# A change to a kernel

A Trainium2 kernel in raw Bass. Each change is traced through the code before it is run; then its result is given, and at the end why.

## The inputs

From the reference program:

~~~python
D_MODEL = 1024
BATCH = 1
SEQ = 256
DEPTH = 2
ROPE_THETA = 10000.0
NORM_EPS = 1e-6
NEG_INF = -1e30
TINY = 1e-30
D_FF = 2816
Q_BLOCK = 128
MLA_HEADS = 8
MLA_NOPE = 64
MLA_ROPE = 32
MLA_V = 64
MLA_Q_LORA = 256
MLA_KV_LORA = 128
GLA_HEADS = 4
GLA_DK = 64
GLA_DV = 128
GLA_GATE_RANK = 16
GLA_GATE_TAU = 16.0
GLA_CHUNK = 64
NSA_HEADS = 16
NSA_KV_GROUPS = 4
NSA_HEAD_DIM = 64
NSA_CMP_LEN = 32
NSA_CMP_STRIDE = 16
NSA_CMP_HIDDEN = 128
NSA_SEL_LEN = 64
NSA_TOP_N = 16
NSA_WINDOW = 512
NSA_Q_BLOCK = 64
NSA_FORCE_SCORE = 1e4
HY_SPLITS = (MLA_Q_LORA, MLA_KV_LORA, MLA_ROPE, GLA_HEADS * GLA_DK, GLA_HEADS * GLA_DK,
             GLA_HEADS * GLA_DV, GLA_GATE_RANK, GLA_HEADS * GLA_DV)
HY_IN = sum(HY_SPLITS)
HY_OUT = MLA_HEADS * MLA_V + GLA_HEADS * GLA_DV
NSA_KV_WIDTH = NSA_KV_GROUPS * NSA_HEAD_DIM
NSA_SPLITS = (NSA_HEADS * NSA_HEAD_DIM,) + (NSA_KV_WIDTH,) * 6 + (NSA_HEADS * 3,)
NSA_IN = sum(NSA_SPLITS)
NSA_OUT = NSA_HEADS * NSA_HEAD_DIM
H_NA = 4
def setup_inputs(seed=0):
    out = dict(first_inputs(seed))
    for name, value in second_inputs(seed + 1).items():
        if name != "x":
            out[name + "_2"] = value
    return out
def setup_inputs(seed=0):
    import zlib
    import numpy as np
    out = dict(_drawn_inputs(seed))
    spreads = {}
    factors = {'mla_q_norm': 8.0,
     'mla_kv_norm': 5.238,
     'gla_out_norm': 5.513,
     'nsa_pos_k': 8.0,
     'q_norm_g_2': 5.713,
     'k_norm_g_2': 5.696,
     'norm2_g_2': 3.517,
     'conv_b_2': 5.088,
     'rpb_2': 4.168}
    for name, (base, spread) in spreads.items():
        noise = np.random.default_rng([zlib.crc32(name.encode()), seed]).standard_normal(out[name].shape)
        drawn = base * np.exp(spread * noise) if base else spread * noise
        out[name] = jnp.asarray(drawn.astype(out[name].dtype))
    for name, factor in factors.items():
        out[name] = (out[name] * factor).astype(out[name].dtype)
    return out
~~~

## The kernel

This version passes the check below. Parts that the changes do not touch are left out, as marked.

~~~python
from contextlib import ExitStack
import numpy as np
import concourse.bass as bass
from concourse import mybir
F32 = mybir.dt.float32
F32R = mybir.dt.float32r
BF16 = mybir.dt.bfloat16
I32 = mybir.dt.int32
ALU = mybir.AluOpType
ACT = mybir.ActivationFunctionType
X_AXIS = mybir.AxisListType.X
P = 128
S = 256
NT = S // P
D = 1024
KD = D // P
# ... lines 17 to 21 left out
UNIT = 2048
S_BANKS = (0, 1, 6, 7)
T_BANKS = (2, 3)
NRAW = 3
NSPLIT = 3
HY_W = dict(cq=256, ckv=128, kr=32, gq=256, gk=256, gv=512, ga=16, gr=512)
HY_ORDER = ("gq", "gk", "ckv", "kr", "ga", "cq", "gv", "gr")
HY_GQ, HY_GK, HY_CKV, HY_KR, HY_GA, HY_CQ, HY_GV, HY_GR = (sum(HY_W[m] for m in HY_ORDER[:i]) for i in range(8))
HY_IN = sum(HY_W.values())
MLA_H, MLA_NOPE, MLA_ROPE, MLA_QK = 8, 64, 32, 96
GLA_H, GLA_DV, GLA_C, GLA_R = 4, 128, 64, 16
# ... lines 33 to 35 left out
NS_IN = sum(NS_W.values())
# ... lines 37 to 48 left out
SEC_KINDS = ((QC, 8, 0, 1, 384), (QD, 12, 8, 4, 384), (QA, 8, 20, 7, 256))
SEC_S, SEC_T, SEC_O = (4, 5), 6, 7
# ... lines 51 to 58 stand in the diff
FFN_NORM = [0, 2, 3, 5, 7, 9]
N_PAR = 26
OUT_UNITS = 4
_at, U = 0, {}
# ... lines 63 to 66 left out
    U[_name] = _at
    _at += _n
N_UNITS = _at
# ... lines 70 to 78 stand in the diff
                                       for n in (FT_GROUPS, FT_A, FT_D))
PROJ0 = {"hy": 0, "nsa": 8, "sec0": 19, "sec1": 29}
# ... lines 81 to 106 left out
        lo, hi = C[name]
# ... lines 108 to 137 left out
        one = tables(t, 500000.0, 16)[f]
# ... lines 139 to 142 left out
def build(nc, stream, consts, gains, conv, x, positions, pos_rows, cmp_w1, cmp_w2, final_gain, gla_gain,
          gla_a2, gla_ba, q_gain2, k_gain2, rpb2, out):
    ctx = ExitStack()
    with ctx:
        def sb(name, shape, dt=F32):
            return ctx.enter_context(nc.sbuf_tensor(name, shape, dt))
        def sem(name):
            return ctx.enter_context(nc.semaphore(name))
        bank = [ctx.enter_context(nc.psum_tensor(f"bank{i}", [P, 512], F32)) for i in range(8)]
        raw = sb("raw", [P, NRAW, UNIT])
        w_hi = sb("w_hi", [P, NSPLIT, UNIT], F32R)
        w_lo = sb("w_lo", [P, NSPLIT, UNIT], F32R)
        X = sb("X", [P, NT, D])
        xt_hi = sb("xt_hi", [P, KD, S], F32R)
        xt_lo = sb("xt_lo", [P, KD, S], F32R)
        proj = sb("proj", [P, NT, NS_IN])
        work = sb("work", [P, 2 * 2048])
        QT = sb("QT", [P, 16 * S])
        KT = sb("KT", [P, 12 * S])
        O = sb("O", [P, NT, D])
        prob = sb("prob", [P, 2048])
# ... lines 164 to 183 left out
        rsin = sb("rsin", [P, 3, 48])
        rcos = sb("rcos", [P, 3, 48])
        neg_half = sb("neg_half", [P, 56])
        ss = sb("ss", [P, 56])
        ms = sb("ms", [P, 56])
        rstd = sb("rstd", [P, 56])
        x_rstd = sb("x_rstd", [P, 11, NT])
# ... lines 191 to 196 left out
        sums = sb("sums", [P, 4, 2])
# ... lines 198 to 202 left out
        def const(name):
            return cst[:, C[name][0]:C[name][1]]
# ... lines 205 to 211 left out
        qk = QT[:, :].rearrange("p (h s) -> p h s", s=S)
        raw_in = [sem(f"raw_in{i}") for i in range(NRAW)]
        hi_done, lo_done = sem("hi_done"), sem("lo_done")
        hi_half, lo_half = sem("hi_half"), sem("lo_half")
        unit_used = sem("unit_used")
# ... lines 217 to 223 left out
        xt_ps, xth, xtl = sem("xt_ps"), sem("xth"), sem("xtl")
        actg_done, mul_done, hh_done, hl_done = sem("actg_done"), sem("mul_done"), sem("hh_done"), sem("hl_done")
        cv_mid, cv_left, cv_done = sem("cv_mid"), sem("cv_left"), sem("cv_done")
        fc_in, fg_done = sem("fc_in"), sem("fg_done")
        pj_evac = sem("pj_evac")
        ft_ready_d, ft_ready_p = sem("ft_ready_d"), sem("ft_ready_p")
        ft_ps, ft_a, ft_d = sem("ft_ps"), sem("ft_a"), sem("ft_d")
        s_done, nm_done, exp_done, t_done = sem("s_done"), sem("nm_done"), sem("exp_done"), sem("t_done")
        pt_evac, pv_done = sem("pt_evac"), sem("pv_done")
        p_scaled = sem("p_scaled")
# ... lines 234 to 241 stand in the diff
                "o", "ms", "rs", "sr", "ot", "sq"))
        c_w, c_dup, c_tp, c_m, c_h, c_b, c_hid, c_kc, c_kr, c_kt, c_kcT, c_s, c_sc, c_e, c_p, c_pt, c_pe, \
            c_gate, c_gt = (sem("c_" + n) for n in (
                "w", "dup", "tp", "m", "h", "b", "hid", "kc", "kr", "kt", "kcT", "s", "sc", "e", "p", "pt", "pe",
                "gate", "gt"))
        b_in = sem("b_in")
        e_sq, e_ms, e_rs, e_m, e_mr = (sem("e_" + n) for n in ("sq", "ms", "rs", "m", "mr"))
        o_part, o_added = sem("o_part"), sem("o_added")
# ... lines 250 to 258 left out
        def ffn_steps(eng, f, triple, aside=None):
# ... lines 260 to 273 left out
            return ccol[:, l, n, c:c + 1] if i is None else ccol[:, l, n, bass.ds(c, 1)]
# ... lines 275 to 281 stand in the diff
            c = (NS_VS, NS_VW)[br] + g * 64
# ... lines 283 to 306 left out
        o_sq = work[:, 1024:2048].rearrange("p (a s) -> p a s", s=S)
        def kind_of(place):
# ... lines 309 to 317 stand in the diff
            if stage == "nsa":
                return [([(lambda t, c=c: proj[:, t, c:c + P]) for c in NSA_TILES[2 * g:2 * g + 2]], P,
# ... lines 320 to 329 left out
        def nsa_keys(ps, g):
            lo, hi = 8 + 4 * (g - 4), 9 + 4 * (g - 4)
            return [(qk[r, k:k + 3:2, :], ps[rows, :].rearrange("p (h s) -> p h s", h=2))
                    for k, rows in ((lo, LOW), (hi, HIGH)) for r in (LOW, HIGH)]
        def gqa_keys_low(ps):
            return [(qk[LOW, 13:15, :], ps[LOW, S:2 * S].unsqueeze(1).to_broadcast([64, 2, S])),
                    (qk[LOW, 15, :], ps[HIGH, S:2 * S])]
        def gqa_keys_high(ps):
# ... lines 338 to 344 stand in the diff
            return 0.125 if stage == "nsa" and g < NS_H // 4 else 1.0
# ... lines 346 to 358 left out
        gla_kd, gla_za, gla_ln, gla_la, gla_kdt = (KT[:, i * 512:(i + 1) * 512] for i in range(5))
# ... lines 360 to 365 stand in the diff
        m_k = work[:, 2048:2048 + 1280].rearrange("p (g s) -> p g s", g=5)
        m_v = work[:, 0:1280].rearrange("p (g s) -> p g s", g=5)
# ... lines 368 to 384 left out
        def rope_heads(eng, lnk, view, off, half, cos_t, sin_t, tmp):
            n = view.shape[1]
            x1 = view[:, :, off:off + half]
            x2 = view[:, :, off + half:off + 2 * half]
            cos = cos_t.unsqueeze(1).to_broadcast([P, n, half])
            sin = sin_t.unsqueeze(1).to_broadcast([P, n, half])
            t1 = tmp[:, 0:n * half].rearrange("p (h d) -> p h d", h=n)
            t2 = tmp[:, n * half:2 * n * half].rearrange("p (h d) -> p h d", h=n)
            rotate(eng, lnk, x1, x2, cos, sin, t1, t2)
# ... lines 394 to 467 left out
        def _(pe):
# ... lines 469 to 480 left out
            def row_of_rstd(f):
                if f == 0:
                    pe.wait_ge(const_ready, 1)
                pe.wait_ge(diag_done, f + 1)
# ... lines 485 to 491 stand in the diff
                    dst = out_bank[:, t * 256:t * 256 + width]
                    for k in range(KD):
                        if first_turn is not None and t == 0:
                            pe.wait_ge(xtl, 8 * first_turn + k + 1)
                        tok = slice(t * P, (t + 1) * P)
                        cols = slice(k * 256, k * 256 + width)
# ... lines 498 to 504 stand in the diff
                for k in range(KD):
                    cols = slice(k * 256, k * 256 + 48)
# ... lines 507 to 509 left out
                ins.then_inc(unit_used, 1)
            def project(stage, u0, blocks, turn, after=None):
                p0 = PROJ0[stage]
                for c, width in enumerate(blocks):
                    if c >= 4:
                        pe.wait_ge(pj_evac, p0 + c - 3)
                    if stage == "nsa" and c == G_BLOCK:
                        gates(u0 + c, bank[c % 4][0:48, 0:S])
# ... lines 518 to 523 stand in the diff
            def mix_out(m):
                u0 = U[f"mix{m}"]
                turn = TURN[f"m{m}"]
                for c in range(OUT_UNITS):
                    u = u0 + c
                    pe.wait_ge(lo_done, u + 1)
                    sl = u % 3
# ... lines 531 to 597 left out
            def feature_major(stage, lo=0, hi=None):
                a0, d0 = FT_A0[stage], FT_D0[stage]
                for g, (srcs, rows, _) in list(enumerate(ft_groups(stage)))[lo:hi]:
                    before = ft_before(stage, g)
                    if before is not None:
                        if before % 2 == 0:
                            pe.wait_ge(ft_a, a0 + before // 2 + 1)
                        else:
                            pe.wait_ge(ft_d, d0 + before // 2 + 1)
                    for n, src in enumerate(srcs):
# ... lines 608 to 614 stand in the diff
                        return
# ... lines 616 to 639 left out
                def values(m):
                    if m < 0:
# ... lines 642 to 647 stand in the diff
                    ob = bank[4 + pair % 2]
                    if stage == "nsa" and br == 0:
# ... lines 650 to 663 left out
                                          stop=last).then_inc(pv_done, 1)
# ... lines 665 to 670 stand in the diff
            def sec_mixer(l):
# ... lines 672 to 869 left out
            def hybrid_step(c):
# ... lines 871 to 881 left out
                if c == 4:
                    pe.wait_ge(g_ev, 2)
                    for t in range(NT):
                        ins = pe.matmul(bank[7][:, t * 256:(t + 1) * 256], gla_aT[0:GLA_R + 1, t * P:(t + 1) * P],
# ... lines 886 to 898 stand in the diff
                        for t in range(NT):
                            ins = pe.transpose(bank[4][:, (a * 2 + t) * P:(a * 2 + t + 1) * P],
                                               proj[:, t, HY_CQ + a * P:HY_CQ + (a + 1) * P], ident)
                    ins.then_inc(mla_tp, 1)
# ... lines 903 to 908 stand in the diff
                    for t in range(NT):
                        for h in range(GLA_H):
# ... lines 911 to 916 left out
                    for t in range(NT):
                        for a in range(2):
# ... lines 919 to 929 stand in the diff
                            cols = slice(k * 768 + c0, k * 768 + c0 + n)
                            o = bank[UQ_BANKS[t][c0 // 512]][:, 0:n]
# ... lines 932 to 942 stand in the diff
                    for a in range(2):
                        ins = pe.matmul(bank[GLA_KV_BANKS[c]][:, a * 256:(a + 1) * 256],
# ... lines 945 to 952 stand in the diff
                st = gla_st.rearrange("p (a c v) -> p a c v", a=2, c=4)
                for t in range(NT):
# ... lines 955 to 961 stand in the diff
                        cs = [c for c in (2 * t, 2 * t + 1) if c > 0]
# ... lines 963 to 983 stand in the diff
                        for t in range(NT):
                            c = 512 + (2 * b + kk) * P
# ... lines 986 to 998 stand in the diff
# ... lines 999 to 1057 left out
            norm(0)
# ... lines 1059 to 1064 stand in the diff
            norm(2)
# ... lines 1066 to 1070 left out
            pe.wait_ge(pj_evac, PROJ0["nsa"] + len(NSA_BLOCKS))
            wait_ft("nsa")
# ... lines 1073 to 1082 left out
        def _(act):
# ... lines 1084 to 1088 left out
            def split(u, i=None):
                if u >= N_UNITS:
                    return
                sl = u % NSPLIT
# ... lines 1093 to 1099 stand in the diff
                    if r:
# ... lines 1101 to 1103 left out
                    act.activation(squared[:, t, half], X[:, t, half], ACT.Square,
                                   accum_out=ss[:, q:q + 1]).then_inc(sq_done, 1)
# ... lines 1106 to 1129 left out
            def project(stage, u0, blocks, after=None, before=None):
                for c, width in enumerate(blocks):
                    if before:
                        before(c)
                    split(u0 + c + NSPLIT)
                    act.wait_ge(unit_used, u0 + c + 1)
                    if stage == "nsa" and c == G_BLOCK:
                        act.activation(gate_t, bank[c % 4][0:48, 0:S], ACT.Copy).then_inc(pj_evac, 1)
                        continue
                    r, at = {"hy": 1, "nsa": 4}[stage], sum(blocks[:c])
                    if c == 0:
                        act.wait_ge(rstd_done, r + 1)
                    for t in range(NT):
                        ins = act.activation(proj[:, t, at:at + width], bank[c % 4][:, t * 256:t * 256 + width], ACT.Copy,
                                             scale=x_rstd[:, r, t:t + 1])
                    ins.then_inc(pj_evac, 1)
                    if after:
                        after(c)
# ... lines 1148 to 1306 left out
            def feature_major(stage, lo=0, hi=None):
                g0 = FT_G0[stage]
                for g, (srcs, rows, dst) in list(enumerate(ft_groups(stage)))[lo:hi]:
                    if g % 2:
# ... lines 1311 to 1320 stand in the diff
                        ins.then_inc(ft_a, 1)
# ... lines 1322 to 1328 stand in the diff
                    act.wait_ge(nm_done, j0 + i + 1)
                    if i >= 4:
                        act.wait_ge(t_done, j0 + i - 3)
                    for qt in range(NT):
                        n = ncols(job, qt)
                        act.activation(p_of(i, qt, 0, n), bank[S_BANKS[i % 4]][:, qt * S:qt * S + n], ACT.Exp,
                                       bias=negmax[:, i % 4, qt:qt + 1],
                                       accum_out=sums[:, i % 4, qt:qt + 1]).then_inc(exp_done, 1)
                def evac(i):
                    act.wait_ge(t_done, j0 + i + 1)
                    if i >= 2:
                        act.wait_ge(pv_done, j0 + i - 1)
                    n = P * len(pt_blocks(jobs[i]))
                    act.activation(pts_of(i, 0, n), bank[T_BANKS[i % 2]][:, 0:n], ACT.Copy).then_inc(pt_evac, 1)
                for m in range(n_duos(stage) + 2):
# ... lines 1344 to 1349 stand in the diff
                    pair_out(stage, pair_done(stage, m - 2))
            def hybrid_step(c):
                if c == 3:
                    act.wait_ge(g_tp, 1)
                    act.activation(gla_q, bank[4][:, :], ACT.Copy, scale=0.125).then_inc(g_ev, 1)
                    act.wait_ge(g_tp, 3)
                    act.wait_ge(g_evd, 1)
                    act.activation(gla_aT[0:GLA_R, :], bank[6][0:GLA_R, 0:S], ACT.Copy).then_inc(g_ev, 1)
# ... lines 1358 to 1403 left out
            def pair_out(stage, pair):
# ... lines 1405 to 1407 left out
                act.activation(xt_hi[:, pair + (4 if stage == "mla" else 0), :], bank[4 + pair % 2][:, 0:S],
                               ACT.Copy).then_inc(xth, 1)
# ... lines 1410 to 1412 left out
            act.wait_ge(rope_arg, 1)
# ... lines 1414 to 1449 stand in the diff
            norm(3)
# ... lines 1451 to 1463 left out
        def _(dve):
# ... lines 1465 to 1469 left out
            def split(u, i=None):
                if u >= N_UNITS:
# ... lines 1472 to 1479 stand in the diff
                dve.wait_ge(sq_done, 4 * r + 4)
                link(dve.tensor_scalar(ms[:, 0:NT], ss[:, 0:4:2], 1.0 / D, EPS, ALU.mult, ALU.add))
# ... lines 1482 to 1521 left out
            def project(u0, blocks, after=None, before=None):
                for c in range(len(blocks)):
                    if before:
                        before(c)
                    split(u0 + c + NSPLIT)
                    if after:
                        after(c)
# ... lines 1529 to 1733 left out
            def feature_major(stage, lo=0, hi=None):
                g0 = FT_G0[stage]
                for g, (srcs, rows, dst) in list(enumerate(ft_groups(stage)))[lo:hi]:
                    if g % 2 == 0:
                        continue
                    dve.wait_ge(ft_ps, g0 + g + 1)
                    if stage == "nsa" and g == 5:
                        for to, src in nsa_keys(bank[ft_bank(stage, g)], g):
                            ins = dve.tensor_copy(to, src)
                        ins.then_inc(ft_d, 1)
# ... lines 1744 to 1750 stand in the diff
                        return
# ... lines 1752 to 1764 left out
                def scale(i):
# ... lines 1766 to 1776 left out
                            ins = dve.tensor_scalar(v, v, rsum[:, i % 4, qt:qt + 1], None, ALU.mult)
# ... lines 1778 to 1786 stand in the diff
                for m in (n_duos(stage) - 2, n_duos(stage) - 1):
                    lo_part(pair_done(stage, m))
            def hybrid_step(c):
                if c == 2:
                    dve.wait_ge(pj_evac, 1)
# ... lines 1792 to 1808 left out
                if c == 6:
# ... lines 1810 to 1817 left out
                    dve.tensor_tensor(chunks(gla_d), b4, last, ALU.subtract).then_inc(g_d, 1)
# ... lines 1819 to 1822 left out
                    for half in range(2):
                        dst = qz[:, :, half:4:2, half * 64:half * 64 + 64]
# ... lines 1825 to 1831 stand in the diff
                        ins = dve.tensor_tensor(gla_am[:, e * 512:(e + 1) * 512].rearrange("p (h i) -> p h i", h=4),
                                                bank[4 + e][:, :].rearrange("p (h i) -> p h i", h=4), tri, ALU.mult)
                    ins.then_inc(g_am, 1)
            def nsa_step(c):
                p0 = PROJ0["nsa"]
                if c == 1:
                    dve.wait_ge(pj_evac, p0 + 1)
# ... lines 1839 to 1927 left out
            dve.tensor_copy(na_mask_b[:, :], const("na_mask"))
# ... lines 1929 to 1935 stand in the diff
# ... lines 1936 to 1938 left out
                for a in range(2):
                    for hh in range(2):
                        r = slice(64 * hh, 64 * hh + 64)
                        kv = bank[GLA_KV_BANKS[c]][r, a * 256 + hh * P:a * 256 + (hh + 1) * P]
                        if c == 0:
                            ins = dve.tensor_copy(st[r, a, 1, :], kv)
                        else:
# ... lines 1946 to 1976 stand in the diff
            norm(3)
# ... lines 1978 to 1994 left out
        def _(pool):
# ... lines 1996 to 2019 left out
            pool.wait_ge(pj_evac, 3)
            pool.wait_ge(rope_tab, 2)
            for t in range(NT):
                v = proj[:, t, HY_KR:HY_KR + 32].rearrange("p (h d) -> p h d", h=1)
# ... lines 2024 to 2035 stand in the diff
                    for k in range(KD):
                        pool.dma_start(f_col[:, k:k + 1], final_gain[k * P:(k + 1) * P].unsqueeze(1)).then_inc(fc_in, 16)
# ... lines 2038 to 2041 left out
            pool.wait_ge(pj_evac, p0 + 2)
# ... lines 2043 to 2081 left out
        u0 = U[f"ffn{f}"]
# ... lines 2083 to 2087 left out
    def project(u0, w, blocks):
        for c, n in enumerate(blocks):
            columns(u0 + c, w, sum(blocks[:c]), n)
    def reorder(w, widths, order):
        at = dict(zip(widths, np.cumsum([0] + list(widths.values()))))
# ... lines 2093 to 2128 left out
def kernel(**inputs):
# ... lines 2130 to 2133 left out
    for name, v in _lay_out({k: np.asarray(v) for k, v in inputs.items()}).items():
        v = np.ascontiguousarray(v)
        arrays[f"in_{name}"] = v
        args.append(nc.dram_tensor(f"in_{name}", v.shape, mybir.dt.from_np(v.dtype), kind="ExternalInput").ap())
    args.append(nc.dram_tensor("out_0", (1, S, D), F32, kind="ExternalOutput").ap())
# ... lines 2139 to 2141 left out
~~~

## The check

Each version is built for the chip and then run in the instruction-level simulator with its race detector on. The run must end, and the outputs must be finite and agree with the reference within bounds. A version can fail by a data race, a semaphore race, a deadlock, NaN or inf, wrong values, a read of memory that it has not written, or a refusal by the build. The simulator fills memory that was never written with NaN and refuses most reads of bytes that still belong to an earlier tile.

## Change 1, to the kernel above

~~~diff
--- before.py
+++ after.py
@@ -51,8 +51,9 @@
 GRID = 64
 HY_BLOCKS = [256, 256, 176] + [256] * 5
 NSA_BLOCKS = [256] * 6 + [48] + [256] * 4
-GLA_KV_BANKS = (4, 5, 2)
-UQ_BANKS = ((0, 1), (3, 6))
+GLA_KV_BANKS = (4, 5, 7)
+GLA_O_BANKS = (4, 5)
+UQ_BANKS = ((0, 1), (2, 6))
 G_BLOCK = 6
 SEC_BLOCKS = [256] * 10
 FFN_UNITS = 3 * STEPS
@@ -70,9 +71,9 @@
 TURN = {n: q for q, n in enumerate(["n0", "n1", "m0", "n2", "n3", "n4", "m1", "n5",
                                     "n6", "m2", "n7", "n8", "m3", "n9"])}
 JOB0 = {"mla": 0, "nsa": 8, "sec0": 40, "sec1": 56}
-FT_GROUPS = {"mla": 9, "nsa": 6, "sec0": 7, "sec1": 7}
-FT_A = {"mla": 5, "nsa": 3, "sec0": 7, "sec1": 7}
-FT_D = {"mla": 4, "nsa": 3, "sec0": 1, "sec1": 1}
+FT_GROUPS = {"mla": 5, "nsa": 6, "sec0": 7, "sec1": 7}
+FT_A = {"mla": 3, "nsa": 3, "sec0": 7, "sec1": 7}
+FT_D = {"mla": 2, "nsa": 3, "sec0": 1, "sec1": 1}
 FT_G0, FT_A0, FT_D0 = {}, {}, {}
 for _s in FT_GROUPS:
     FT_G0[_s], FT_A0[_s], FT_D0[_s] = (sum(n[m] for m in FT_GROUPS if list(FT_GROUPS).index(m) < list(FT_GROUPS).index(_s))
@@ -234,8 +235,9 @@
         o_copied, o_sum = sem("o_copied"), sem("o_sum")
         dve_own, act_own, pool_own = sem("dve_own"), sem("act_own"), sem("pool_own")
         const_ready, rope_arg, rope_tab = sem("const_ready"), sem("rope_arg"), sem("rope_tab")
-        mla_sq, mla_ms, mla_rs, mla_cn, mla_tp, mla_ch, mla_cl, mla_q, mla_kv, mla_up = (
-            sem("mla_" + n) for n in ("sq", "ms", "rs", "cn", "tp", "ch", "cl", "q", "kv", "up"))
+        uq_ps, mla_kd, g_oup = sem("uq_ps"), sem("mla_kd"), sem("g_oup")
+        mla_sq, mla_ms, mla_rs, mla_cn, mla_tp, mla_ch, mla_cl, mla_q, mla_kv, mla_up, mla_kt = (
+            sem("mla_" + n) for n in ("sq", "ms", "rs", "cn", "tp", "ch", "cl", "q", "kv", "up", "kt"))
         g_tp, g_ev, g_evd, g_z, g_ln, g_la, g_b, g_bt, g_d, g_e, g_qk, g_a, g_am, g_kt, g_kd, g_kv, g_st, g_o, \
             g_ms, g_rs, g_sr, g_ot, g_sq = (sem("g_" + n) for n in (
                 "tp", "ev", "evd", "z", "ln", "la", "b", "bt", "d", "e", "qk", "a", "am", "kt", "kd", "kv", "st",
@@ -275,7 +277,7 @@
         LOW, HIGH, BOTH = slice(0, 64), slice(64, 128), slice(0, MLA_QK)
         heads = {}
         heads["mla"] = [dict(q=h, k=8 + h, rows=BOTH, causal=True,
-                             v=lambda kt, h=h: work[:, 2048 + kt * 1024 + h * 128 + 64:2048 + kt * 1024 + h * 128 + 128])
+                             v=lambda kt, h=h: O[:, kt, h * 64:(h + 1) * 64])
                         for h in range(MLA_H)]
         def nsa_job(p, br, e):
             g = p // 2
@@ -309,9 +311,7 @@
             return 0 if place < 3 else 1 if place < 6 else 2
         def ft_groups(stage):
             if stage == "mla":
-                gs = [([(lambda t, h=h: work[:, 2048 + t * 1024 + h * 128:2048 + t * 1024 + h * 128 + 64])
-                        for h in (2 * g, 2 * g + 1)], 64, qk[0:64, 8 + 2 * g:10 + 2 * g, :]) for g in range(4)]
-                gs.append(([lambda t: proj[:, t, HY_KR - 64:HY_KR + 32]], 96, None))
+                gs = [([lambda t: proj[:, t, HY_KR - 64:HY_KR + 32]], 96, None)]
                 gs += [([(lambda t, h=h: prob[:, t * 768 + h * 96:t * 768 + h * 96 + 96])
                          for h in (2 * g, 2 * g + 1)], 96, qk[0:96, 2 * g:2 * g + 2, :]) for g in range(4)]
                 return gs
@@ -338,7 +338,9 @@
             return [(qk[HIGH, 14:16, :], ps[HIGH, S:2 * S].unsqueeze(1).to_broadcast([64, 2, S])),
                     (qk[HIGH, 13, :], ps[LOW, S:2 * S])]
         def ft_bank(stage, g):
-            return g % 4 if stage != "nsa" else 4 + g % 4 if g < 4 else 4 + g % 2
+            if stage == "mla":
+                return (6, 0, 1, 2, 3)[g]
+            return 4 + g % 4 if g < 4 else 4 + g % 2
         def ft_before(stage, g):
             return max((q for q in range(g) if ft_bank(stage, q) == ft_bank(stage, g)), default=None)
         def ft_scale(stage, g):
@@ -360,6 +362,12 @@
         gla_aT = KT[:, 2560:2816]
         gla_qz, gla_am, gla_st, gla_sr = (work[:, i * 1024:(i + 1) * 1024] for i in range(4))
         ct_hi, ct_lo = (h[:, :, :].rearrange("p b (a s) -> p (b a) s", s=S) for h in (h_hi, h_lo))
+        def unit_halves(u, dst, *srcs):
+            sl = u % NSPLIT
+            if u == U["ukv"]:
+                return [dst[:, sl, 0:1024].rearrange("p (b h d) -> p h b d", b=2, d=64)] +                        [a[:, sl, 0:1024].rearrange("p (h b d) -> p h b d", b=2, d=64) for a in srcs]
+            n = 1536 if u == U["uq"] else UNIT
+            return [a[:, sl, 0:n] for a in (dst,) + srcs]
         def chunks(ap):
             return ap.rearrange("p (a c i) -> p a c i", a=2, c=4)
         dup = work[:, 0:2048].rearrange("p (m t g e d) -> p m t g e d", m=2, t=2, g=4, e=2)
@@ -485,7 +493,7 @@
                 for t in range(NT):
                     ins = pe.matmul(bank[7][:, t * P:(t + 1) * P], const("ones"), rstd_diag[:, t, :], start=True, stop=True)
                 ins.then_inc(row_ps, 1)
-            def token_major(u, name, width, out_bank, first_turn):
+            def token_major(u, name, width, out_bank, first_turn, between=None, units=1):
                 pe.wait_ge(lo_done, u + 1)
                 sl = u % 3
                 for t in range(NT):
@@ -498,7 +506,9 @@
                         pe.matmul(dst, xt_hi[:, k, tok], w_hi[:, sl, cols], start=(k == 0), stop=False)
                         pe.matmul(dst, xt_hi[:, k, tok], w_lo[:, sl, cols], start=False, stop=False)
                         ins = pe.matmul(dst, xt_lo[:, k, tok], w_hi[:, sl, cols], start=False, stop=(k == KD - 1))
-                ins.then_inc(unit_used, 1)
+                    if between and t == 0:
+                        between()
+                ins.then_inc(unit_used, units)
             def gates(u, dst):
                 pe.wait_ge(lo_done, u + 1)
                 sl = u % NSPLIT
@@ -518,6 +528,9 @@
                         continue
                     if stage == "nsa" and c == G_BLOCK + 4:
                         pe.wait_ge(c_gate, 1)
+                    if stage == "hy" and c == 7:
+                        token_major(u0 + c, stage, width, bank[c % 4], None, chunk_products, 2)
+                        continue
                     token_major(u0 + c, stage, width, bank[c % 4], turn if c == 0 else None)
                     if after:
                         after(c)
@@ -608,7 +621,7 @@
                         for t in range(NT):
                             ins = pe.transpose(bank[ft_bank(stage, g)][0:rows, (2 * n + t) * P:(2 * n + t + 1) * P], src(t), ident)
                     ins.then_inc(ft_ps, 1)
-            def attention(stage):
+            def attention(stage, aside=None):
                 jobs, j0 = heads[stage], JOB0[stage]
                 def scores(m):
                     if m >= n_duos(stage):
@@ -642,6 +655,8 @@
                         return
                     per = JOBS_PER_PAIR[stage] // 2
                     pair, br = m // per, m % per
+                    if stage == "mla" and m == 0:
+                        pe.wait_ge(xtl, 8 * TURN["m0"] + 4)
                     if br == 0 and pair >= 2:
                         pe.wait_ge(xtl, 8 * TURN["m0" if stage == "mla" else "m1"] + (4 if stage == "mla" else 0)
                                    + pair - 1)
@@ -665,6 +680,8 @@
                 scores(0)
                 for m in range(n_duos(stage)):
                     scores(m + 1)
+                    if aside and m == 0:
+                        aside()
                     turn_p(m)
                     values(m - 1)
                 values(n_duos(stage) - 1)
@@ -886,13 +903,6 @@
                                         a2[:, :], start=True, stop=True)
                     ins.then_inc(g_z, 1)
                 if c == 5:
-                    pe.wait_ge(g_la, 1)
-                    for a in range(2):
-                        for t in range(NT):
-                            ins = pe.matmul(bank[6][:, (a * 2 + t) * P:(a * 2 + t + 1) * P],
-                                            gla_la[:, t * 256 + a * P:t * 256 + (a + 1) * P], const("block_tri"),
-                                            start=True, stop=True)
-                    ins.then_inc(g_b, 1)
                     pe.wait_ge(mla_cn, 4)
                     pe.wait_ge(g_evd, 3)
                     for a in range(2):
@@ -903,6 +913,13 @@
                     for t in range(NT):
                         ins = pe.transpose(bank[5][:, t * P:(t + 1) * P], proj[:, t, HY_CKV:HY_CKV + P], ident)
                     ins.then_inc(mla_tp, 1)
+                    pe.wait_ge(g_la, 1)
+                    for a in range(2):
+                        for t in range(NT):
+                            ins = pe.matmul(bank[6][:, (a * 2 + t) * P:(a * 2 + t + 1) * P],
+                                            gla_la[:, t * 256 + a * P:t * 256 + (a + 1) * P], const("block_tri"),
+                                            start=True, stop=True)
+                    ins.then_inc(g_b, 1)
                 if c == 6:
                     pe.wait_ge(g_qk, 2)
                     pe.wait_ge(mla_cl, 3)
@@ -919,11 +936,15 @@
                             ins = pe.transpose(bank[6][:, (t * 2 + a) * P:(t * 2 + a + 1) * P],
                                                gla_kd[:, a * S + t * P:a * S + (t + 1) * P], ident)
                     ins.then_inc(g_kt, 1)
+                    queries_up()
             def queries_up():
                 u = U["uq"]
                 pe.wait_ge(lo_done, u + 1)
                 sl = u % 3
                 for t in range(NT):
+                    pe.wait_ge(pj_evac, 6 + t)
+                    if t == 1:
+                        pe.wait_ge(g_kd, 1)
                     tok = slice(t * P, (t + 1) * P)
                     for c0, n in ((0, 512), (512, 256)):
                         for k in range(2):
@@ -932,11 +953,10 @@
                             pe.matmul(o, ct_hi[:, k, tok], w_hi[:, sl, cols], start=(k == 0), stop=False)
                             pe.matmul(o, ct_hi[:, k, tok], w_lo[:, sl, cols], start=False, stop=False)
                             ins = pe.matmul(o, ct_lo[:, k, tok], w_hi[:, sl, cols], start=False, stop=(k == 1))
-                ins.then_inc(unit_used, 1)
-            def gla():
+                    ins.then_inc(uq_ps, 1)
+            def chunk_products():
                 pe.wait_ge(g_kd, 1)
                 pe.wait_ge(g_am, 1)
-                pe.wait_ge(pj_evac, 7)
                 for c in range(3):
                     r = slice(64 * (c % 2), 64 * (c % 2) + 64)
                     t = c // 2
@@ -945,8 +965,28 @@
                                         gla_kdt[r, (t * 2 + a) * P:(t * 2 + a + 1) * P],
                                         proj[r, t, HY_GV + a * 256:HY_GV + (a + 1) * 256], start=True, stop=True)
                     ins.then_inc(g_kv, 1)
+                pe.wait_ge(mla_q, 4)
+                feature_major("mla", 0, 1)
+            def keys_values_up():
+                u = U["ukv"]
+                pe.wait_ge(lo_done, u + 1)
+                sl = u % 3
+                for g in range(4):
+                    o = bank[g // 2][:, g % 2 * S:(g % 2 + 1) * S]
+                    two = slice(g * P, (g + 1) * P)
+                    pe.matmul(o, w_hi[:, sl, two], ct_hi[:, 2, :], start=True, stop=False)
+                    pe.matmul(o, w_lo[:, sl, two], ct_hi[:, 2, :], start=False, stop=False)
+                    ins = pe.matmul(o, w_hi[:, sl, two], ct_lo[:, 2, :], start=False, stop=True)
+                ins.then_inc(mla_kt, 1)
                 pe.wait_ge(pj_evac, 8)
-                queries_up()
+                for t in range(NT):
+                    tok = slice(t * P, (t + 1) * P)
+                    o = bank[2 + t][:, :]
+                    pe.matmul(o, ct_hi[:, 2, tok], w_hi[:, sl, 512:1024], start=True, stop=False)
+                    pe.matmul(o, ct_hi[:, 2, tok], w_lo[:, sl, 512:1024], start=False, stop=False)
+                    ins = pe.matmul(o, ct_lo[:, 2, tok], w_hi[:, sl, 512:1024], start=False, stop=True)
+                ins.then_inc(unit_used, 1)
+            def gla():
                 pe.wait_ge(g_qk, 3)
                 pe.wait_ge(g_st, 3)
                 qz = gla_qz.rearrange("p (a c i) -> p a c i", a=2, c=4)
@@ -955,7 +995,7 @@
                     for h in range(GLA_H):
                         r = slice(64 * (h % 2), 64 * (h % 2) + 64)
                         a = h // 2
-                        dst = bank[(7, 4)[h % 2]][:, (2 * t + a) * P:(2 * t + a + 1) * P]
+                        dst = bank[GLA_O_BANKS[h % 2]][:, (2 * t + a) * P:(2 * t + a + 1) * P]
                         n = 4 * (h % 2) + 2 * t + a
                         pe.matmul(dst, gla_am[:, n * P:(n + 1) * P],
                                   proj[:, t, HY_GV + h * P:HY_GV + (h + 1) * P], start=True, stop=False)
@@ -963,21 +1003,7 @@
                         for c in cs:
                             ins = pe.matmul(dst, qz[r, a, c, :], st[r, a, c, :], start=False, stop=(c == cs[-1]))
                 ins.then_inc(g_o, 1)
-            def mla():
-                pe.wait_ge(mla_q, 4)
-                u = U["ukv"]
-                pe.wait_ge(lo_done, u + 1)
-                sl = u % 3
-                for t in range(NT):
-                    tok = slice(t * P, (t + 1) * P)
-                    for half in range(2):
-                        cols = slice(half * 512, half * 512 + 512)
-                        o = bank[2 * t + half][:, :]
-                        pe.matmul(o, ct_hi[:, 2, tok], w_hi[:, sl, cols], start=True, stop=False)
-                        pe.matmul(o, ct_hi[:, 2, tok], w_lo[:, sl, cols], start=False, stop=False)
-                        ins = pe.matmul(o, ct_lo[:, 2, tok], w_hi[:, sl, cols], start=False, stop=True)
-                ins.then_inc(unit_used, 1)
-                pe.wait_ge(mla_q, 4)
+            def gla_out_tiles():
                 pe.wait_ge(mla_up, 1)
                 for b in range(2):
                     for kk in range(2):
@@ -986,13 +1012,14 @@
                             ins = pe.transpose(bank[4 + b][:, (kk * 2 + t) * P:(kk * 2 + t + 1) * P],
                                                O[:, t, c:c + P], ident)
                     ins.then_inc(g_ot, 1)
+            def mla():
                 pe.wait_ge(mla_kv, 4)
+                pe.wait_ge(mla_kd, 2)
                 pe.wait_ge(ft_ready_d, 1)
                 pe.wait_ge(ft_ready_p, 1)
-                feature_major("mla")
+                feature_major("mla", 1)
                 wait_ft("mla")
-                pe.wait_ge(xtl, 8 * TURN["m0"] + 4)
-                attention("mla")
+                attention("mla", gla_out_tiles)
             def nsa_step(c):
                 if c == 3:
                     pe.wait_ge(c_dup, 2)
@@ -1059,6 +1086,7 @@
             ffn(0)
             norm(1)
             project("hy", U["hy_in"], HY_BLOCKS, TURN["n1"], hybrid_step)
+            keys_values_up()
             gla()
             mla()
             mix_out(0)
@@ -1093,7 +1121,8 @@
                 act.wait_ge(raw_in[sl], on(16 * (u // NRAW + 1), 32, i))
                 if u >= NSPLIT:
                     act.wait_ge(unit_used, on(u - NSPLIT + 1, 6, i))
-                act.activation(w_hi[:, sl, :], raw[:, sl, :], ACT.Copy).then_inc(hi_done, 1)
+                to, src = unit_halves(u, w_hi, raw)
+                act.activation(to, src, ACT.Copy).then_inc(hi_done, 1)
             def squares(r, t):
                 for q in (2 * t, 2 * t + 1):
                     half = slice(q % 2 * 512, q % 2 * 512 + 512)
@@ -1311,10 +1340,8 @@
                         continue
                     act.wait_ge(ft_ps, g0 + g + 1)
                     if dst is None:
-                        src = bank[ft_bank(stage, g)][64:96, 0:S]
-                        for h in range(MLA_H):
-                            ins = act.activation(qk[64:96, 8 + h, :], src, ACT.Copy)
-                        ins.then_inc(ft_a, 1)
+                        src = bank[ft_bank(stage, g)][64:96, 0:S].unsqueeze(1).to_broadcast([32, MLA_H, S])
+                        act.activation(qk[64:96, 8:16, :], src, ACT.Copy).then_inc(ft_a, 1)
                     elif stage == "nsa" and g == 4:
                         for to, src in nsa_keys(bank[ft_bank(stage, g)], g):
                             ins = act.activation(to, src, ACT.Copy)
@@ -1322,7 +1349,7 @@
                     else:
                         src = bank[ft_bank(stage, g)][0:rows, :].rearrange("p (h s) -> p h s", h=2)
                         act.activation(dst, src, ACT.Copy, scale=ft_scale(stage, g)).then_inc(ft_a, 1)
-            def attention(stage):
+            def attention(stage, aside=None):
                 jobs, j0 = heads[stage], JOB0[stage]
                 def exponentials(i):
                     job = jobs[i]
@@ -1344,6 +1371,8 @@
                     if m < n_duos(stage):
                         exponentials(2 * m)
                         exponentials(2 * m + 1)
+                    if aside and m == 0:
+                        aside()
                     if 1 <= m <= n_duos(stage):
                         evac(2 * m - 2)
                         evac(2 * m - 1)
@@ -1414,36 +1443,44 @@
             act.activation(rsin[:, :, :], red[:, :, :], ACT.Sin).then_inc(rope_tab, 1)
             act.activation(rcos[:, :, :], tmp48[:, :, :], ACT.Sin).then_inc(rope_tab, 1)
             norm(1)
-            project("hy", U["hy_in"], HY_BLOCKS, hybrid_step)
-            act.wait_ge(pj_evac, 8)
-            act.wait_ge(g_kd, 1)
-            act.activation(gla_sr.rearrange("p (t n) -> p t n", t=2), proj[:, :, HY_GR:HY_GR + 512],
-                           ACT.Silu).then_inc(g_sr, 1)
-            act.wait_ge(unit_used, U["uq"] + 1)
+            project("hy", U["hy_in"], HY_BLOCKS[:-1], hybrid_step)
             for t in range(NT):
+                act.wait_ge(uq_ps, t + 1)
                 for c0, n in ((0, 512), (512, 256)):
                     act.activation(prob[:, t * 768 + c0:t * 768 + c0 + n], bank[UQ_BANKS[t][c0 // 512]][:, 0:n], ACT.Copy,
                                    scale=float(MLA_QK) ** -0.5).then_inc(mla_q, 1)
+            feature_major("mla", 0, 1)
+            act.wait_ge(unit_used, U["hy_in"] + 8)
+            for t in range(NT):
+                ins = act.activation(proj[:, t, HY_GR + 256:HY_GR + 512], bank[3][:, t * 256:(t + 1) * 256], ACT.Copy,
+                                     scale=x_rstd[:, 1, t:t + 1])
+            ins.then_inc(pj_evac, 1)
+            act.wait_ge(pj_evac, 8)
+            act.activation(gla_sr.rearrange("p (t n) -> p t n", t=2), proj[:, :, HY_GR:HY_GR + 512],
+                           ACT.Silu).then_inc(g_sr, 1)
+            act.wait_ge(mla_kt, 1)
+            for b in range(2):
+                act.activation(qk[0:64, 8 + 4 * b:12 + 4 * b:2, :], bank[b][0:64, :].rearrange("p (h s) -> p h s", h=2),
+                               ACT.Copy).then_inc(mla_kv, 1)
+            act.wait_ge(unit_used, U["ukv"] + 1)
+            for t in range(NT):
+                act.activation(O[:, t, 0:512], bank[2 + t][:, :], ACT.Copy).then_inc(mla_kv, 1)
+            split(U["hy_in"] + 7 + NSPLIT)
             act.wait_ge(g_o, 1)
             for t in range(NT):
                 for h in range(GLA_H):
-                    src = bank[(7, 4)[h % 2]][:, (2 * t + h // 2) * P:(2 * t + h // 2 + 1) * P]
-                    act.activation(QT[:, 0:P], src, ACT.Square, accum_out=ss[:, 16 + t * 4 + h:17 + t * 4 + h]).then_inc(g_sq, 1)
+                    src = bank[GLA_O_BANKS[h % 2]][:, (2 * t + h // 2) * P:(2 * t + h // 2 + 1) * P]
+                    act.activation(KT[:, 2816:2944], src, ACT.Square, accum_out=ss[:, 16 + t * 4 + h:17 + t * 4 + h]).then_inc(g_sq, 1)
                     act.wait_ge(g_sq, 4 * t + h + 1)
+            feature_major("mla", 1)
             split(U["uq"] + NSPLIT)
-            split(U["ukv"] + NSPLIT)
-            act.wait_ge(unit_used, U["ukv"] + 1)
-            act.wait_ge(mla_up, 1)
-            for t in range(NT):
-                for half in range(2):
-                    act.activation(work[:, 2048 + t * 1024 + half * 512:2048 + t * 1024 + half * 512 + 512],
-                                   bank[2 * t + half][:, :], ACT.Copy).then_inc(mla_kv, 1)
-            for k in range(4):
-                act.wait_ge(g_ot, k // 2 + 1)
-                act.activation(xt_hi[:, k, :], bank[4 + k // 2][:, (k % 2) * S:(k % 2 + 1) * S],
-                               ACT.Copy).then_inc(xth, 1)
-            feature_major("mla")
-            attention("mla")
+            def gla_out_hi():
+                for k in range(4):
+                    act.wait_ge(g_ot, k // 2 + 1)
+                    act.activation(xt_hi[:, k, :], bank[4 + k // 2][:, (k % 2) * S:(k % 2 + 1) * S],
+                                   ACT.Copy).then_inc(xth, 1)
+                split(U["ukv"] + NSPLIT)
+            attention("mla", gla_out_hi)
             mix_out(0)
             norm(2)
             ffn(1)
@@ -1472,8 +1509,9 @@
                     return
                 sl = u % NSPLIT
                 dve.wait_ge(hi_done, on(u + 1, 6, i))
-                dve.tensor_tensor(w_lo[:, sl, :], raw[:, sl, :], w_hi[:, sl, :].bitcast(F32),
-                                  ALU.subtract).then_inc(lo_done, 1)
+                to, src = unit_halves(u, w_lo, raw)
+                hi, _ = unit_halves(u, w_hi, raw)
+                dve.tensor_tensor(to, src, hi.bitcast(F32), ALU.subtract).then_inc(lo_done, 1)
             def mean_squares(lo, n, scale):
                 return dve.tensor_scalar(ms[:, lo:lo + n], ss[:, lo:lo + n], scale, EPS, ALU.mult, ALU.add)
             def mean(r):
@@ -1744,7 +1782,7 @@
                         continue
                     src = bank[ft_bank(stage, g)][0:rows, :].rearrange("p (h s) -> p h s", h=2)
                     dve.tensor_scalar(dst, src, ft_scale(stage, g), None, ALU.mult).then_inc(ft_d, 1)
-            def attention(stage):
+            def attention(stage, early=None, aside=None):
                 jobs, j0 = heads[stage], JOB0[stage]
                 def maxima(i):
                     if i >= len(jobs):
@@ -1778,9 +1816,13 @@
                     ins.then_inc(p_scaled, 1)
                 maxima(0)
                 maxima(1)
+                if early:
+                    early()
                 for m in range(n_duos(stage)):
                     scale(2 * m)
                     scale(2 * m + 1)
+                    if aside and m == 0:
+                        aside()
                     maxima(2 * m + 2)
                     maxima(2 * m + 3)
                     lo_part(pair_done(stage, m - 2))
@@ -1825,7 +1867,6 @@
                         ins = dve.tensor_tensor(dst, chunks(gla_q)[:, :, half:4:2, :], chunks(gla_eb)[:, :, half:4:2, :],
                                                 ALU.mult)
                     ins.then_inc(g_qk, 1)
-                if c == 7:
                     dve.wait_ge(g_a, 1)
                     tri = const("block_tri").unsqueeze(1).to_broadcast([P, 4, P])
                     for e in range(2):
@@ -1929,7 +1970,11 @@
             dve.tensor_copy(causal_b[:, :], const("causal")).then_inc(const_ready, 1)
             ffn(0)
             norm(1)
-            project(U["hy_in"], HY_BLOCKS, None, hybrid_step)
+            project(U["hy_in"], HY_BLOCKS[:-1], None, hybrid_step)
+            dve.wait_ge(mla_q, 2)
+            v = prob[:, 0:768].rearrange("p (h d) -> p h d", h=MLA_H)
+            rope_heads(dve, link, v, MLA_NOPE, 16, rcos[:, 0, 0:16], rsin[:, 0, 0:16], KT[:, 1536:2048])
+            dve.sem_inc(ft_ready_d, 1)
             st = gla_st.rearrange("p (a c v) -> p a c v", a=2, c=4)
             eb = chunks(gla_eb)
             for c in range(3):
@@ -1946,31 +1991,34 @@
                             ins = dve.scalar_tensor_tensor(st[r, a, c + 1, :], st[r, a, c, :], eb[r, a, c, 63:64], kv,
                                                            ALU.mult, ALU.add)
                 ins.then_inc(g_st, 1)
+            dve.wait_ge(mla_kt, 1)
+            for b in range(2):
+                dve.tensor_copy(qk[0:64, 9 + 4 * b:12 + 4 * b:2, :],
+                                bank[b][64:128, :].rearrange("p (h s) -> p h s", h=2)).then_inc(mla_kd, 1)
             dve.wait_ge(g_sr, 1)
             sr8 = gla_sr.rearrange("p (h d) -> p h d", d=P)
             link(dve.tensor_tensor(sr8, sr8, gla_row[:, :].unsqueeze(1).to_broadcast([P, 8, P]), ALU.mult))
+            split(U["hy_in"] + 7 + NSPLIT)
             dve.wait_ge(g_sq, 8)
             mean_squares(16, 8, 1.0 / GLA_DV).then_inc(g_ms, 1)
-            dve.wait_ge(g_rs, 1)
-            for t in range(NT):
-                for h in range(GLA_H):
-                    src = bank[(7, 4)[h % 2]][:, (2 * t + h // 2) * P:(2 * t + h // 2 + 1) * P]
-                    n = 4 * t + h
-                    ins = dve.scalar_tensor_tensor(O[:, t, 512 + h * P:512 + (h + 1) * P], src, rstd[:, 16 + n:17 + n],
-                                                   gla_sr[:, n * P:(n + 1) * P], ALU.mult, ALU.mult)
-            ins.then_inc(mla_up, 1)
-            split(U["uq"] + NSPLIT)
-            dve.wait_ge(mla_q, 2)
-            v = prob[:, 0:768].rearrange("p (h d) -> p h d", h=MLA_H)
-            rope_heads(dve, link, v, MLA_NOPE, 16, rcos[:, 0, 0:16], rsin[:, 0, 0:16], QT[:, 2048:2560])
-            dve.sem_inc(ft_ready_d, 1)
-            split(U["ukv"] + NSPLIT)
-            for k in range(4):
-                dve.wait_ge(xth, 8 * TURN["m0"] + 2 * (k // 2) + 2)
-                dve.tensor_tensor(xt_lo[:, k, :], bank[4 + k // 2][:, (k % 2) * S:(k % 2 + 1) * S],
-                                  xt_hi[:, k, :].bitcast(F32), ALU.subtract).then_inc(xtl, 1)
-            feature_major("mla")
-            attention("mla")
+            feature_major("mla", 1)
+            def gla_outputs():
+                dve.wait_ge(g_rs, 1)
+                for t in range(NT):
+                    for h in range(GLA_H):
+                        src = bank[GLA_O_BANKS[h % 2]][:, (2 * t + h // 2) * P:(2 * t + h // 2 + 1) * P]
+                        n = 4 * t + h
+                        ins = dve.scalar_tensor_tensor(O[:, t, 512 + h * P:512 + (h + 1) * P], src, rstd[:, 16 + n:17 + n],
+                                                       gla_sr[:, n * P:(n + 1) * P], ALU.mult, ALU.mult)
+                ins.then_inc(mla_up, 1)
+                split(U["uq"] + NSPLIT)
+            def gla_out_lo():
+                for k in range(4):
+                    dve.wait_ge(xth, 8 * TURN["m0"] + 2 * (k // 2) + 2)
+                    dve.tensor_tensor(xt_lo[:, k, :], bank[4 + k // 2][:, (k % 2) * S:(k % 2 + 1) * S],
+                                      xt_hi[:, k, :].bitcast(F32), ALU.subtract).then_inc(xtl, 1)
+                split(U["ukv"] + NSPLIT)
+            attention("mla", gla_outputs, gla_out_lo)
             mix_out(0)
             norm(2)
             ffn(1)
@@ -2024,12 +2072,12 @@
                 rope_heads(pool, link, v, 0, 16, rcos[:, t, 0:16], rsin[:, t, 0:16], small[:, 2, :])
             pool.wait_ge(mla_ms, 1)
             inv_sqrt(8, 4).then_inc(mla_rs, 1)
+            pool.wait_ge(mla_q, 4)
+            v = prob[:, 768:1536].rearrange("p (h d) -> p h d", h=MLA_H)
+            rope_heads(pool, link, v, MLA_NOPE, 16, rcos[:, 1, 0:16], rsin[:, 1, 0:16], KT[:, 1024:1536])
+            pool.sem_inc(ft_ready_p, 1)
             pool.wait_ge(g_ms, 1)
             inv_sqrt(16, 8).then_inc(g_rs, 1)
-            pool.wait_ge(mla_q, 4)
-            v = prob[:, 768:1536].rearrange("p (h d) -> p h d", h=MLA_H)
-            rope_heads(pool, link, v, MLA_NOPE, 16, rcos[:, 1, 0:16], rsin[:, 1, 0:16], QT[:, 2560:3072])
-            pool.sem_inc(ft_ready_p, 1)
             for r in (2, 3, 4):
                 norm(r)
                 if r == 3:
~~~

### Trace

Step 1, the diff in order.
- Constants: chunk products go to banks 4, 5, 7, GLA outputs to 4, 5, query up-projection to (0,1) and (2,6). "mla" counts become 5 groups, FT_A 3, FT_D 2.
- Semaphores `uq_ps`, `mla_kd`, `g_oup`, `mla_kt` are added.
- MLA values move from `work` to `O[:, kt, h*64:...]`. The four key groups leave `ft_groups`; `ft_bank` changes. `unit_halves` permutes unit ukv.
- PE: `token_major` takes `between` and `units`; hybrid c=5 is reordered; `queries_up` moves to c=6, `chunk_products` inside c=7; `keys_values_up` and `gla_out_tiles` are new.
- ACT: the split uses views; the rope key becomes one broadcast copy; block 7 is evacuated by hand; square scratch moves to KT[2816:2944]; the GLA tail moves into attention.
- DVE: the g_am part moves from c=7 to c=6; rope scratch, state, odd keys and GLA outputs are reordered.
- Pool: rope for t=1 moves ahead of `g_ms`, with scratch KT[1024:1536].

Step 2, group counts. ACT takes g=0,2,4 (3) and DVE g=1,3 (2), equal to FT_A and FT_D. Banks are 6,0,1,2,3, so `ft_before` is None throughout. For sec stages `ft_bank` would change from g%4 to 4+..., but their FT_A/FT_D of 7 and 1 cannot come from the even/odd split of seven groups (4 and 3), so they appear not to use it. The body of `sec_mixer` is left out.

Step 3, unit accounting. Taking the unit order as hy_in, uq, ukv and h = U["hy_in"], c=6 leaves `unit_used` at h+7, c=7 adds 2 for h+9, and ukv gives h+10 = U["ukv"]+1. `queries_up` needs `lo_done` of unit h+8, split at c=5 with `unit_used` >= h+6. Unit h+9 is split at c=6 with >= h+7. No release of slot (h+8)%3 comes before the c=7 matmuls, and the queries precede them on PE, whose matmuls complete in order. ACT splits h+10, h+11, h+12 in that order, and DVE does too.

Step 4, can the query banks be overwritten early? t=0 waits `pj_evac` 6: blocks 4 and 5, banks 0 and 1, are out. t=1 waits 7: block 6, bank 2, plus `g_kd` 1 for bank 6 after the kd transposes. Widths 512 and 256 fit a bank. ACT copies after `uq_ps` t+1 and raises `mla_q` to 2, then 4.

Step 5, c=7. PE fills t=0 of bank 3, then `chunk_products` waits `g_kd` and `g_am`. Banks 4 and 5 held scores, read before `g_am`; bank 7 held z, consumed before `g_la`. V columns HY_GV 944..1456 are blocks 4 and 5, already in. Bank 6 is rewritten for the rope key only after `mla_q` 4. ACT waits `unit_used` h+8, which the jump to h+9 meets after both halves. Its columns: HY_GR+256 = 1712 = 512+176+1024. Correct.

Step 6, does the rope key transpose read proj before Pool rotates it? The `ft_ready_p` wait no longer precedes group 0. Pool rotates KR, then issues `inv_sqrt(8, 4).then_inc(mla_rs, 1)`. The normalised latents behind `mla_cn` need that rstd, and PE waited `mla_cn` 4 at c=5. Each Pool core finishes its share in order, and the rope helper must end with a wait or an explicit drain for the `pool.sem_inc` right after it to mean anything; `rotate` itself is left out. The chain holds. Columns 576..639 are normalised ckv and give unused rows.

Step 7, permuted ukv. Raw h*128+b*64+d goes to b*512+h*64+d, with h=8. The low part uses the same permuted hi view, so hi + lo matches. Key group g uses columns g*128.., heads 2g and 2g+1 on rows 0..63 and 64..127 of bank g//2. ACT writes slots 8,10 then 12,14 from the low rows; DVE writes 9,11 then 13,15. ACT and DVE may touch bank 0 together but in different quadrants, which the Trainium skill (PSUM) states run clean. The second `start=True` in a bank clears only bits; the first group is already complete. Values use columns 512..1023, head h at h*64, as O is read. Banks 2 and 3 are free by `mla_q` 4 and `pj_evac` 8.

Step 8, scratch and aliases. KT[1536:2048] is gla_la; its reader g_b is in order before `uq_ps`. KT[1024:1536] is gla_ln, spent before la. The rope needs 2*8*16 = 256 columns. KT[2816:2944] lies past gla_aT, which ends at 2816, and below 3072. Does the early write of QT[64:96, 2048:4096] or QT[0:64, 2048:4096] hit `gla_eb`, which DVE still reads for the states? And does the early write of prob hit gla_q? The definitions of gla_q and gla_eb are left out. The old ACT wrote prob after `uq`, with no wait for `g_st`, so eb is not in prob[0:1536]. The QT question stays open on unseen lines; nothing printed shows an overlap.

Step 9, c=5 reorder. PE now waits `mla_cn` 4 before producing g_b. A cycle would need the normalisation, or what it waits for, to stand after a wait that rests on g_b; the printed use of b4 is at c=6, and the rest is left out. Moving g_am to DVE c=6 is safe: PE's scores need only `g_qk` 2 and `mla_cl` 3, which are requested earlier than g_am.

Step 10, run out the tail. PE keys, `mla_kt`; ACT copies four (`mla_kv` 4); DVE finishes states (g_kv 1..3), then `mla_kd` 2. PE `gla` waits `g_st` 3, so banks 4 and 5 are read before being overwritten. ACT squares give `g_sq` 8, DVE gives `g_ms`, and Pool has already done its rope, needing only `mla_q` 4. PE then waits `mla_kv`, `mla_kd` and both ready counts, and transposes to banks 0..3, all evacuated.

Step 11, attention start. scores(0), scores(1) use banks 0,1,6,7. Bank 7 was read before `g_st` 3, bank 6 by `wait_ft`. DVE does maxima(0), maxima(1), then `gla_outputs`, raising `mla_up`. Its split of uq+3 has its hi part from ACT before attention. PE transposes O into 4 and 5 after `mla_up`, hence after DVE's reads; ACT copies, DVE subtracts after scale(0), scale(1). Those need exponentials(0), (1), which ACT issues before `gla_out_hi`. No cycle. Does values(0) overwrite bank 4? `if stage == "mla" and m == 0: pe.wait_ge(xtl, 8 * TURN["m0"] + 4)` blocks it until both tiles are read. gla_sr in work[3072:4096] is read while exponentials write; the old values sat in that range during attention, so p_of avoids it.

Step 12, operands. The broadcast copy is [32,8,256] from PSUM partitions 64..95; shapes agree and outputs to QT are fp32. Pool touches no PSUM.

Step 13, weighing. No fault is established on the printed lines. The riskiest access is the early QT key write beside unseen gla_eb; among visible ones it is values(0) into bank 4, closed by the xtl wait. The forecast is that the version passes, with the unseen QT layout and the c=5 order as what could overturn it.

Verdict before the run: it passes the check (chance of passing: 73 in 100).

### Result

The version passed the check. It also gave the right result on a Trainium2 chip.

## Why change 1 passed

A near version failed with a data race:

~~~text
PsumBankConflict: PSUM bank conflict (core 0): PE WRITE(bank4) and the earlier PE WRITE(bank4) both use PSUM bank 4, partitions 0-31, and nothing orders them: the earlier instruction is PE instruction #1824 and engine PE is only synchronized with PE instructions through #1804. PSUM collision: two Tensor Engine matmuls from different row tiles (stationary operands at SBUF partitions 0 and 64, tiling mode 64x128) write the same PSUM bank quadrant (partitions 0-127 and 0-127) without ordering. The PE array runs different row tiles of one tiling mode concurrently; on trn2 this is NRT error 1004 (PSUM_COLLISION) at 4 or more fp32 columns per matmul and silently wrong sums at 1-2 columns.
[cut]
~~~

From that version to this one:

~~~diff
--- before.py
+++ after.py
@@ -996,5 +996,5 @@
                         r = slice(64 * (h % 2), 64 * (h % 2) + 64)
                         a = h // 2
-                        dst = bank[GLA_O_BANKS[t]][:, h * P:(h + 1) * P]
+                        dst = bank[GLA_O_BANKS[h % 2]][:, (2 * t + a) * P:(2 * t + a + 1) * P]
                         n = 4 * (h % 2) + 2 * t + a
                         pe.matmul(dst, gla_am[:, n * P:(n + 1) * P],
@@ -1003,5 +1003,5 @@
                         for c in cs:
                             ins = pe.matmul(dst, qz[r, a, c, :], st[r, a, c, :], start=False, stop=(c == cs[-1]))
-                    ins.then_inc(g_o, 1)
+                ins.then_inc(g_o, 1)
             def gla_out_tiles():
                 pe.wait_ge(mla_up, 1)
@@ -1466,12 +1466,11 @@
             for t in range(NT):
                 act.activation(O[:, t, 0:512], bank[2 + t][:, :], ACT.Copy).then_inc(mla_kv, 1)
+            split(U["hy_in"] + 7 + NSPLIT)
+            act.wait_ge(g_o, 1)
             for t in range(NT):
-                act.wait_ge(g_o, t + 1)
                 for h in range(GLA_H):
-                    src = bank[GLA_O_BANKS[t]][:, h * P:(h + 1) * P]
+                    src = bank[GLA_O_BANKS[h % 2]][:, (2 * t + h // 2) * P:(2 * t + h // 2 + 1) * P]
                     act.activation(KT[:, 2816:2944], src, ACT.Square, accum_out=ss[:, 16 + t * 4 + h:17 + t * 4 + h]).then_inc(g_sq, 1)
                     act.wait_ge(g_sq, 4 * t + h + 1)
-                if t == 0:
-                    split(U["hy_in"] + 7 + NSPLIT)
             feature_major("mla", 1)
             split(U["uq"] + NSPLIT)
@@ -2008,5 +2007,5 @@
                 for t in range(NT):
                     for h in range(GLA_H):
-                        src = bank[GLA_O_BANKS[t]][:, h * P:(h + 1) * P]
+                        src = bank[GLA_O_BANKS[h % 2]][:, (2 * t + h // 2) * P:(2 * t + h // 2 + 1) * P]
                         n = 4 * t + h
                         ins = dve.scalar_tensor_tensor(O[:, t, 512 + h * P:512 + (h + 1) * P], src, rstd[:, 16 + n:17 + n],
~~~

The easiest place to break was the GLA output in `gla()`. Head h contracts `qz[r, a, c, :]` with `st[r, a, c, :]` on rows `64 * (h % 2)`, so even heads use the row tile at partition 0 and odd heads the one at 64. The Trainium skill (PSUM page) and the message give the rule: matmuls from different row tiles of one tiling mode must not write the same PSUM bank quadrant at the same time, and issue order on PE is not enough.

The line that keeps this is `dst = bank[GLA_O_BANKS[h % 2]][:, (2 * t + a) * P:(2 * t + a + 1) * P]`: even heads go to bank 4, odd heads to bank 5, four 128-column tiles each. `chunk_products` fits too: c=0 puts rows 0 to 63 in bank 4 and c=1 puts rows 64 to 127 in bank 5.

The near version had `bank[GLA_O_BANKS[t]][:, h * P:(h + 1) * P]`, so all four heads of t=0 shared bank 4. Its message reports two PE writes to bank 4 with stationary operands at partitions 0 and 64. The pair is likely the `qz` products of an even and an odd head; the message names no lines. Separate columns did not help, nor did the full-height `gla_am` matmul issued between heads. ACT and DVE read by the same `h % 2` expression. The near version on a chip: not run.

The trace in hindsight. The pass was reached without its central reason: step 10 checked banks 4 and 5 only for earlier readers, and no step compared the row tiles of the `qz` products with their banks. Step 13 named the early QT write and values(0) as riskiest instead. Steps 3, 4, 5 and 7 hold on recount, for example 512 + 176 + 1024 = 1712 and `unit_used` h+7, h+9, h+10. Step 6 (`rotate` and the chain to `mla_cn`), step 8 (where `gla_eb` and `gla_q` lie), step 9 (the c=5 order) and step 2 (the sec stages) rested on left-out lines. The result settles those doubts for this build: no race and no deadlock was found, and the chip result was right.

To carry over. When a change reassigns PSUM banks of matmuls that contract over 64 rows, list each one's start partition beside its bank, and check that no two different row tiles of one tiling mode write the same PSUM bank quadrant without a wait or an explicit drain between them, even at separate columns.
